# A change to a kernel

A Trainium2 kernel in Tile. Each change is traced through the code before it is run; then its result is given, and at the end why.

## The inputs

From the reference program:

~~~python
D_MODEL = 1024
BATCH = 1
SEQ = 1024
DEPTH = 2
CTX_LEN = 256
GRID_W = 64
N_MIXERS = 3
MIXER_POOL = 0
MIXER_ATTN = 1
MIXER_RET = 2
POOL_WINDOWS = (2, 4, 8, 16)
POOL_GROUP = D_MODEL // 4
ATTN_HEADS = 8
ATTN_KV_HEADS = 2
ATTN_HEAD_DIM = D_MODEL // ATTN_HEADS
ATTN_GROUP = ATTN_HEADS // ATTN_KV_HEADS
Q_BLOCK = 128
ROPE_THETA = 10000.0
RET_HEADS = 4
RET_DK = D_MODEL // RET_HEADS
RET_DV = 2 * D_MODEL // RET_HEADS
RET_CHUNK = 128
D_FF = 2816
CONV_WIDTH = 3
EPS = 1e-6
kernel_name = 'hybrid_pool_gqa_retention_convffn_dit'
_drawn_inputs = setup_inputs
def setup_inputs(seed: int = 0) -> dict:
    key = jax.random.key(seed)
    ks = jax.random.split(key, 22)
    n_pool, n_attn, n_ret = _layer_counts()
    d = D_MODEL
    def nrm(k, shape):
        return jax.random.normal(k, shape, jnp.float32)
    def w(k, shape, fan_in, gain=1.0):
        return nrm(k, shape) * (gain * fan_in ** -0.5)
    def ones_noise(k, shape):
        return 1.0 + 0.05 * nrm(k, shape)
    decay_base = jnp.asarray(np.log(2.0 ** (5 + np.arange(RET_HEADS)) - 1.0).astype(np.float32))
    return {
        'x': nrm(ks[0], (BATCH, SEQ, d)),
        'c': nrm(ks[1], (BATCH, d)),
        'ctx': nrm(ks[2], (BATCH, CTX_LEN, d)),
        'c_ctx': nrm(ks[3], (d,)),
        'ada_w': w(ks[4], (DEPTH, d, 6 * d), d, 0.5),
        'ada_b': 0.01 * nrm(ks[5], (DEPTH, 6 * d)),
        'norm_w': ones_noise(ks[6], (DEPTH, 2, d)),
        'pool_w': w(ks[7], (n_pool, 4, POOL_GROUP, POOL_GROUP), POOL_GROUP),
        'pool_b': 0.01 * nrm(ks[8], (n_pool, d)),
        'pool_scale': ones_noise(ks[9], (n_pool, d)),
        'attn_w_qkv': w(ks[10], (n_attn, d, (ATTN_HEADS + 2 * ATTN_KV_HEADS) * ATTN_HEAD_DIM), d),
        'attn_q_gain': ones_noise(ks[11], (n_attn, ATTN_HEAD_DIM)),
        'attn_k_gain': ones_noise(ks[12], (n_attn, ATTN_HEAD_DIM)),
        'attn_w_o': w(ks[13], (n_attn, ATTN_HEADS * ATTN_HEAD_DIM, d), ATTN_HEADS * ATTN_HEAD_DIM),
        'ret_w_in': w(ks[14], (n_ret, d, 2 * RET_HEADS * RET_DK + 2 * RET_HEADS * RET_DV), d),
        'ret_decay_logit': decay_base[None, None, :] + 0.1 * nrm(ks[15], (n_ret, 2, RET_HEADS)),
        'ret_gn_w': ones_noise(ks[16], (n_ret, RET_HEADS * RET_DV)),
        'ret_w_out': w(ks[17], (n_ret, RET_HEADS * RET_DV, d), RET_HEADS * RET_DV),
        'ffn_w_up': w(ks[18], (DEPTH, d, 2 * D_FF), d),
        'ffn_conv_w': w(ks[19], (DEPTH, CONV_WIDTH, 2 * D_FF), CONV_WIDTH),
        'ffn_conv_b': 0.01 * nrm(ks[20], (DEPTH, 2 * D_FF)),
        'ffn_w_down': w(ks[21], (DEPTH, D_FF, d), D_FF),
    }
def setup_inputs(seed=0):
    import zlib
    import numpy as np
    out = dict(_drawn_inputs(seed))
    spreads = {}
    factors = {'ctx': 8.0,
     'c_ctx': 3.441,
     'ada_b': 3.839,
     'pool_b': 8.0,
     'pool_scale': 3.914,
     'attn_q_gain': 8.0,
     'attn_k_gain': 8.0,
     'ffn_conv_b': 8.0}
    for name, (base, spread) in spreads.items():
        noise = np.random.default_rng([zlib.crc32(name.encode()), seed]).standard_normal(out[name].shape)
        drawn = base * np.exp(spread * noise) if base else spread * noise
        out[name] = __import__('jax').numpy.asarray(drawn.astype(out[name].dtype))
    for name, factor in factors.items():
        out[name] = (out[name] * factor).astype(out[name].dtype)
    return out
~~~

## The kernel

This version passes the check below. Parts that the changes do not touch are left out, as marked.

~~~python
from contextlib import ExitStack
import numpy as np
import concourse.bass as bass
import concourse.tile as tile
from concourse import mybir
from concourse.masks import make_identity
from concourse._compat import with_exitstack
F32 = mybir.dt.float32
F32R = mybir.dt.float32r
AF = mybir.ActivationFunctionType
ALU = mybir.AluOpType
AX = mybir.AxisListType
PSUM = bass.MemoryType.PSUM
DRAM = bass.MemoryType.DRAM
P = 128
D = 1024
KT = D // P
LAT = 1024
CTX = 256
TOK = LAT + CTX
NT = TOK // P
NLT = LAT // P
DFF = 2816
NJ = DFF // P
HEADS = 8
KVH = 2
HD = 128
EPS = 1e-6
GRID_W = 64
ROPE_THETA = 10000.0
WINDOWS = (2, 4, 8, 16)
SEGS = ((0, LAT), (LAT, CTX))
HEAP = 216
TM = 176
CH0 = ((0, 512), (512, 512), (1024, 256))
BAND = sum(P + w - 1 for w in WINDOWS)
BOFF = [sum(P + v - 1 for v in WINDOWS[:g]) for g in range(4)]
EOFF = [sum(v // 2 for v in WINDOWS[:g]) for g in range(4)]
EOFF += [sum(v // 2 for v in WINDOWS) + sum(v // 2 - 1 for v in WINDOWS[:g]) for g in range(4)]
EDGE = sum(v - 1 for v in WINDOWS)
CH1 = ((0, 512), (512, 512))
def _rope_table():
    pos = np.arange(LAT)
    axis = HD // 2
    inv = np.float32(ROPE_THETA) ** (-np.arange(0, axis, 2, dtype=np.float32) / np.float32(axis))
    row = (pos // GRID_W).astype(np.float32)[:, None] * inv
    col = (pos % GRID_W).astype(np.float32)[:, None] * inv
    t = np.concatenate([np.cos(row), np.cos(col), np.sin(row), np.sin(col)], axis=1)
    return np.ascontiguousarray(t.astype(np.float32))
# ... lines 50 to 55 left out
        def block(q, count):
            inside = (p >= q - h) & (p < q + h)
            return inside * (np.float32(1) / count.astype(np.float32)) - (p == q).astype(np.float32)
# ... lines 59 to 66 left out
def backbone(ctx: ExitStack, tc: tile.TileContext, io, out: bass.AP, dbg=None):
    nc = tc.nc
    x_in = io["x"].rearrange("b s d -> (b s) d")
    ctx_in = io["ctx"].rearrange("b s d -> (b s) d")
    ada_w = io["ada_w"]
    dram = ctx.enter_context(tc.tile_pool(name="dram", bufs=1, space=DRAM))
    x2_d = dram.tile([LAT, D], F32, name="x2_d")
    row_d = dram.tile([4, D], F32, name="row_d")
    nc.alloc_sbuf_tensor("arena", [P, HEAP * 256], F32)
    arena0 = nc.sbuf_base - HEAP * 1024
    cp = ctx.enter_context(tc.tile_pool(name="const", bufs=1))
    pp = ctx.enter_context(tc.tile_pool(name="psum", bufs=1, space=PSUM))
    ident = cp.tile([P, P], F32, name="ident")
    ones = cp.tile([P, 2, 32], F32, name="ones")
    c_t = cp.tile([P, KT, 32], F32, name="c_t")
    cols = cp.tile([P, 160], F32, name="cols")
    conv = [cp.tile([P, 4, 2 * NJ], F32, name=f"conv{l}") for l in range(2)]
    gain = cp.tile([P, 2, HD], F32, name="gain")
    mod = cp.tile([P, 2, 6, 2, KT], F32, name="mod")
    zs = cp.tile([P, KT, 2], F32, name="zs")
    mixa = cp.tile([P, 2, KT], F32, name="mixa")
    mixb = cp.tile([P, 2, KT], F32, name="mixb")
    st = cp.tile([P, 4, 16], F32, name="st")
    hs = cp.tile([P, 4, 4, 8], F32, name="hs")
    stt = cp.tile([P, 8, 4], F32, name="stt")
    placed = {}
    psum = pp.tile([P, 8 * 512], F32, name="psum")
    def at(kb, *shape, r=False):
        n, o = int(np.prod(shape)), int(round(kb * 1024))
        key = o, n, r
        if key not in placed:
            placed[key] = nc.alloc_sbuf_tensor_at(
                f"a{o}_{n}{'r' if r else ''}", [P, n], F32R if r else F32, offset=arena0 + o).ap()
        v = placed[key]
        if len(shape) == 2:
            v = v.rearrange("p (a b) -> p a b", b=shape[1])
        elif len(shape) == 3:
            v = v.rearrange("p (a b c) -> p a b c", b=shape[1], c=shape[2])
        return v
    class Ring:
        def __init__(self, items):
            self.items, self.n = list(items), 0
        def __call__(self):
            self.n += 1
            return self.items[(self.n - 1) % len(self.items)]
    def bank(b):
        return psum[:, b * 512 : (b + 1) * 512]
    tm_lat, tm_ctx = at(TM, NLT, D), at(TM + 4 * NLT, NT - NLT, D)
    def tm(i, *cut):
        v = tm_lat[:, i] if i < NLT else tm_ctx[:, i - NLT]
        return v[:, cut[0] : cut[1]] if cut else v
    def tm_pair(i):
        return tm_lat[:, i : i + 2] if i < NLT else tm_ctx
    make_identity(nc, ident)
    nc.gpsimd.memset(ones, 0.0)
    for s in range(2):
        nc.gpsimd.memset(ones[:, s, s : s + 1], 1.0)
    nc.gpsimd.memset(c_t, 0.0)
    def split(hi, lo, src, lo_eng=None):
        nc.scalar.copy(hi, src)
        (lo_eng or nc.gpsimd).tensor_tensor(out=lo, in0=src, in1=hi.bitcast(F32), op=ALU.subtract)
    def mm3(ps, lh, ll, rh, rl, first, last):
        nc.tensor.matmul(ps, lh, rh, start=first, stop=False)
        nc.tensor.matmul(ps, lh, rl, start=False, stop=False)
        nc.tensor.matmul(ps, ll, rh, start=False, stop=last)
    def rstd_a(ss, n_mean, m, r):
        nc.vector.tensor_scalar(out=m, in0=ss, scalar1=1.0 / n_mean, scalar2=EPS, op0=ALU.mult, op1=ALU.add)
        nc.scalar.activation(r, m, AF.Sqrt)
    def rstd_b(m, r, t):
        nc.vector.reciprocal(r, r)
        nc.vector.scalar_tensor_tensor(out=t, in0=m, scalar=-0.5, in1=r, op0=ALU.mult, op1=ALU.mult)
        nc.vector.tensor_tensor(out=t, in0=t, in1=r, op=ALU.mult)
        nc.vector.scalar_tensor_tensor(out=r, in0=t, scalar=1.5, in1=r, op0=ALU.add, op1=ALU.mult)
    def rstd_from(ss, n_mean, m, r, t):
        rstd_a(ss, n_mean, m, r)
        rstd_b(m, r, t)
    ctx.enter_context(tc.manual_schedule())
    todo = []
    def on(t, *fns):
        for fn in fns:
            todo.append((t, len(todo), fn))
    raw = Ring(at(160 + 4 * q, D) for q in range(4))
    dts = [(at(10 * k, TOK, r=True), at(10 * k + 5, TOK, r=True)) for k in range(KT)]
    pwl = [(at(80 + 16 * s, 4, 2, 256, r=True), at(88 + 16 * s, 4, 2, 256, r=True)) for s in range(2)]
    pwr = at(144, 4, 2, 256)
    bw = 2.125
    bands = [at(112 + bw * v, BAND) for v in range(3)]
    scaled = [at(112 + bw * (3 + i), BAND) for i in range(NT)]
    edges = at(139.75, EDGE)
    arow0 = Ring(at(140 + q, 256) for q in range(2))
    stage, ones_t = at(142, P), at(142.5, P)
    mixrow = [at(112 + 4 * s, D) for s in range(2)]
    xh2 = [at(o, D) for o in (120, 124, 128, 132, 136, 112, 116, 144, 96, 100)]
    ys = Ring(at(152 + 4 * q, D) for q in range(2))
    r0, r1 = at(152, P), at(152.5, P)
    rcc = at(155, P)
    rc = [at(153 + 0.5 * q, P) for q in range(4)]
    one = Ring(bank(b) for b in range(7))
    zero = at(156, 512, r=True)[0:1]
    nc.gpsimd.memset(at(158, 512)[0:1], 0.0)
    nc.scalar.copy(zero, at(158, 512)[0:1])
    nc.gpsimd.memset(ones_t, 1.0)
    nc.scalar.dma_start(rcc[0:8], io["c"].rearrange("b (k p) -> (b k) p", p=P))
    nc.scalar.dma_start(rcc[8:16], io["c_ctx"].rearrange("(k p) -> k p", p=P))
    for i in range(NT):
        src = x_in[i * P : (i + 1) * P] if i < NLT else ctx_in[(i - NLT) * P : (i - NLT + 1) * P]
        nc.sync.dma_start(tm(i), src)
        if i == 2:
            nc.sync.dma_start(bands[0], io["band"][:, 0:BAND])
            nc.sync.dma_start(edges, io["band"][:, BAND : BAND + EDGE])
    def rows_load():
        nc.scalar.dma_start(r0[0:48], ada_b_rows(io, 0))
        nc.scalar.dma_start(r0[48:80], io["norm_w"].rearrange("l s (k p) -> (l s k) p", p=P))
        nc.scalar.dma_start(r0[80:88], io["pool_b"].rearrange("l (k p) -> (l k) p", p=P))
        nc.scalar.dma_start(r0[88:96], io["pool_scale"].rearrange("l (k p) -> (l k) p", p=P))
    def rows_load2():
        nc.scalar.dma_start(r1[0:48], ada_b_rows(io, 1))
        for l in range(2):
            nc.scalar.dma_start(rc[2 * l][0:88], io["ffn_conv_w"][l, 0:2].rearrange("t (k p) -> (t k) p", p=P))
            nc.scalar.dma_start(rc[2 * l + 1][0:44], io["ffn_conv_w"][l, 2].rearrange("(k p) -> k p", p=P))
            nc.scalar.dma_start(rc[2 * l + 1][44:88], io["ffn_conv_b"][l].rearrange("(k p) -> k p", p=P))
        nc.scalar.dma_start(gain[:, 0], io["attn_q_gain"].partition_broadcast(P).rearrange("p a b -> p (a b)"))
        nc.scalar.dma_start(gain[:, 1], io["attn_k_gain"].partition_broadcast(P).rearrange("p a b -> p (a b)"))
    loads, loaded = [], {}
    units0 = (1, 2, 0, 4, 3, 5)
    def ada_in(n):
        u, k = units0[n // KT], n % KT
        loaded["a", n] = raw()
        nc.sync.dma_start(loaded["a", n], ada_w[0, k * P : (k + 1) * P, u * D : (u + 1) * D])
    def pw_in():
        for g in range(4):
            nc.sync.dma_start(pwr[:, g], io["pool_w"][0, g].rearrange("(k p) c -> p k c", p=P))
    def pump():
        if loads:
            loads.pop(0)()
    adab = [cols[:, 16:64], cols[:, 112:160]]
    normw = cols[:, 64:96].rearrange("p (l s k) -> p l s k", l=2, s=2)
    poolb = cols[:, 96:104]
    poolscale = cols[:, 104:112]
    def rows_in(src, a, b):
        pt, n = one(), b - a
        nc.tensor.transpose(pt[:, 0:n], src[0:n], ident[0:n, 0:n])
        nc.vector.tensor_copy(cols[:, a:b], pt[:, 0:n])
    def silu_c():
        nc.scalar.activation(c_t[:, :, 0], cols[:, 0:8], AF.Silu)
        nc.scalar.activation(c_t[:, :, 1], cols[:, 8:16], AF.Silu)
    def rows_in2():
        pt = bank(6)
        nc.tensor.transpose(pt[:, 0:48], r1[0:48], ident[0:48, 0:48])
        nc.vector.tensor_copy(cols[:, 112:160], pt[:, 0:48])
        for l in range(2):
            pt = bank(6)
            nc.tensor.transpose(pt[:, 0:88], rc[2 * l][0:88], ident[0:88, 0:88])
            nc.tensor.transpose(pt[:, 88:176], rc[2 * l + 1][0:88], ident[0:88, 0:88])
            nc.vector.tensor_copy(conv[l], pt[:, 0:176].rearrange("p (t k) -> p t k", t=4))
    def to_row(src, n, r, ps, stg):
        nc.tensor.transpose(ps[0 : n * KT, 0:P], src, ident)
        nc.vector.tensor_copy(stg[0 : n * KT], ps[0 : n * KT, 0:P])
        nc.sync.dma_start(row_d[r : r + n].rearrange("s (k p) -> (s k) p", p=P), stg[0 : n * KT])
    def row_in(dst, r):
        nc.sync.dma_start(dst, row_d[r : r + 1].partition_broadcast(P).rearrange("p a b -> p (a b)"))
    def ada_mm(n):
        wt, k, ps = loaded.pop(("a", n)), n % KT, bank(7)[:, 0:256]
        for j in range(4):
            nc.tensor.matmul(
                ps[32 * j : 32 * j + 32], c_t[:, k, :], wt[:, j * 256 : (j + 1) * 256],
                start=k == 0, stop=k == KT - 1, tile_position=(0, 32 * j))
        pump()
    def ada_out(u, pt):
        row = arow0()
        nc.vector.tensor_copy(row, bank(7)[:, 0:256])
        for b in range(2):
            nc.tensor.transpose(pt[:, b * P : (b + 1) * P], row[:, b * P : (b + 1) * P], ident)
        ptv = pt[:, 0:256].rearrange("p (b j r) -> p b j r", b=2, j=4)
        bias = adab[0][:, u * 8 : u * 8 + 8].rearrange("p (j b) -> p b j", b=2)
        for s in range(2):
            nc.vector.tensor_tensor(
                out=mod[:, 0, u, s].rearrange("p (j b) -> p b j", b=2), in0=ptv[:, :, :, s], in1=bias, op=ALU.add)
    def scale_cols(l, sub, streams):
        for s in range(streams):
            m = mod[:, l, 3 * sub + 1, s]
            nc.vector.scalar_tensor_tensor(
                out=m, in0=m, scalar=1.0, in1=normw[:, l, sub], op0=ALU.add, op1=ALU.mult)
    ss, mm_, rs, tt_ = (st[:, q, 0:NT] for q in range(4))
    def square(i, out_, on_act):
        if on_act:
            nc.scalar.activation(out_, tm(i), AF.Square, accum_out=ss[:, i : i + 1])
        else:
            nc.vector.scalar_tensor_tensor(
                out=out_, in0=tm(i), scalar=1.0, in1=tm(i), op0=ALU.mult, op1=ALU.mult, accum_out=ss[:, i : i + 1])
    def rstd_of(a, b):
        rstd_from(ss[:, a:b], D, mm_[:, a:b], rs[:, a:b], tt_[:, a:b])
    def make_bands():
        o = 0
        for v in (1, 2):
            nc.gpsimd.tensor_copy(bands[v], bands[0])
            for g, w in enumerate(WINDOWS):
                n = w // 2 if v == 1 else w // 2 - 1
                q = BOFF[g] + (w // 2 - 1 if v == 1 else P)
                if n:
                    nc.gpsimd.tensor_copy(bands[v][:, q : q + n], edges[:, o : o + n])
                o += n
    def scale_band(i):
        v = 1 if i in (0, NLT) else 2 if i in (NLT - 1, NT - 1) else 0
        nc.vector.tensor_scalar(out=scaled[i], in0=bands[v], scalar1=rs[:, i : i + 1], scalar2=1.0,
                                op0=ALU.mult, op1=ALU.mult)
    def window(kt, o, n):
        g = kt // 2
        w = WINDOWS[g]
        so, sn = next((a, m) for a, m in SEGS if a <= o < a + m)
        tiles = list(range(o // P, (o + n) // P))
        tiles += [i for i in (tiles[0] - 1, tiles[-1] + 1) if so <= i * P < so + sn]
        parts = []
        for i in tiles:
            first = i * P - w // 2 + 1
            a, b = max(first, o), min(i * P + P + w // 2, o + n)
            if a < b:
                parts.append((i, a, b, BOFF[g] - first))
        ps = one()
        nc.tensor.matmul(ps[:, 0:n], zero[:, 0:P], zero[:, 0:n], start=True, stop=False)
        for q, (i, a, b, sh) in enumerate(parts):
            nc.tensor.matmul(ps[:, a - o : b - o], tm(i, kt * P, (kt + 1) * P), scaled[i][:, a + sh : b + sh],
                             start=False, stop=q == len(parts) - 1)
        hi, lo = (d[:, o : o + n] for d in dts[kt])
        split(hi, lo, ps[:, 0:n], nc.vector)
    def fold_scale(s, kt):
        g, b = divmod(kt, 2)
        hi, lo, a = pwl[s][0][:, g, b], pwl[s][1][:, g, b], mod[:, 0, 1, s, kt : kt + 1]
        nc.scalar.activation(hi, pwr[:, g, b], AF.Copy, scale=a)
        nc.vector.scalar_tensor_tensor(out=lo, in0=pwr[:, g, b], scalar=a, in1=hi.bitcast(F32),
                                       op0=ALU.mult, op1=ALU.subtract)
    pairs = Ring(psum[:, q * D : (q + 1) * D] for q in range(3))
    def mix_cols():
        for s in range(2):
            nc.vector.tensor_tensor(out=mixa[:, s], in0=mod[:, 0, 2, s], in1=poolscale, op=ALU.mult)
    def mix_row(s):
        y = ys()
        nc.vector.tensor_tensor(
            out=y.rearrange("p (k c) -> p k c", k=KT), in0=ident[:, None].broadcast_to([P, KT, P]),
            in1=mixa[:, s, :, None].broadcast_to([P, KT, P]), op=ALU.mult)
        for c in (0, 512):
            nc.tensor.matmul(bank(6), ones_t, y[:, c : c + 512], start=True, stop=True)
            nc.scalar.copy(mixrow[s][:, c : c + 512], bank(6))
    def mix(i):
        s = int(i >= NLT)
        ps = pairs()
        for g in range(4):
            for b in range(2):
                hi, lo = (d[:, i * P : (i + 1) * P] for d in dts[2 * g + b])
                mm3(ps[:, g * 256 : (g + 1) * 256], hi, lo, pwl[s][0][:, g, b], pwl[s][1][:, g, b], b == 0, b == 1)
        mixps[i] = ps
    mixps = {}
    def mix_out(i, eng):
        y = ys()
        nc.vector.tensor_tensor(out=y, in0=mixps.pop(i), in1=mixrow[int(i >= NLT)], op=ALU.mult)
        eng.tensor_tensor(out=tm(i), in0=tm(i), in1=y, op=ALU.add)
    def shift_cols(ps):
        for s in range(2):
            sh = mod[:, 0, 0, s]
            for g, w in enumerate(WINDOWS):
                k2 = slice(2 * g, 2 * g + 2)
                nc.vector.tensor_scalar(out=zs[:, k2, s], in0=sh[:, k2], scalar1=float(w), scalar2=1.0 / w,
                                        op0=ALU.mult, op1=ALU.mult)
            nc.vector.tensor_tensor(out=zs[:, :, s], in0=zs[:, :, s], in1=sh, op=ALU.subtract)
        for g in range(4):
            for oc in range(2):
                k = 2 * g + oc
                for b in range(2):
                    nc.tensor.matmul(ps[:, 2 * k : 2 * k + 2], pwr[:, g, b, oc * P : (oc + 1) * P], zs[:, 2 * g + b],
                                     start=b == 0, stop=b == 1)
        psv = ps[:, 0 : 2 * KT].rearrange("p (k s) -> p k s", s=2)
        for s in range(2):
            nc.vector.tensor_tensor(out=mixb[:, s], in0=psv[:, :, s], in1=poolb, op=ALU.add)
            nc.vector.tensor_tensor(out=mixb[:, s], in0=mixb[:, s], in1=mixa[:, s], op=ALU.mult)
    brow = [at(144 + 4 * s, D) for s in range(2)]
    def add_bias(i, eng):
        eng.tensor_tensor(out=tm(i), in0=tm(i), in1=brow[int(i >= NLT)], op=ALU.add)
    def square2(i):
        square(i, xh2[i], True)
    def norm2(i):
        nc.vector.tensor_scalar(out=xh2[i], in0=tm(i), scalar1=rs[:, i : i + 1], scalar2=None, op0=ALU.mult)
    def arrive(n):
        return 21 + 1.64 * (n + 1) + 3.4 * (n >= KT)
    loads += [lambda n=n: ada_in(n) for n in range(5 * KT)]
    loads[KT] = lambda: (pw_in(), ada_in(KT))
    for _ in range(4):
        pump()
    rows_load()
    on(5, lambda: rows_in(rcc, 0, 16), silu_c)
    on(26, lambda: rows_in(r0, 16, 112))
    on(20, rows_load2)
    on(8, make_bands)
    on(42, rows_in2)
    junk = Ring(at(64 + 4 * q, D) for q in range(4))
    for i in range(NT):
        on(4 + 1.65 * i, lambda i=i: square(i, junk(), i % 3 < 2))
    on(12.4, lambda: rstd_of(0, 5))
    on(20.8, lambda: rstd_of(5, NT))
    for i in range(NT):
        on(14 if i < 5 else 22, lambda i=i: scale_band(i))
    for c, (o, n) in enumerate(CH0):
        for kt in range(KT):
            on((16, 25.5, 34)[c] + kt * (1.05, 1.05, 0.55)[c], lambda kt=kt, o=o, n=n: window(kt, o, n))
    for n in range(5 * KT):
        on(arrive(n), lambda n=n: ada_mm(n))
    for q, u in enumerate(units0[:5]):
        on(arrive(KT * q + 7) + 0.1, lambda u=u, q=q: ada_out(u, bank(6) if q else one()))
    on(arrive(7) + 0.2, lambda: scale_cols(0, 0, 2))
    for s in range(2):
        for kt in range(KT):
            on(39 + 3.2 * s + 0.4 * kt, lambda s=s, kt=kt: fold_scale(s, kt))
    t = arrive(15) + 0.2
    on(t, mix_cols, lambda: mix_row(0))
    on(t + 12, lambda: mix_row(1))
    t = arrive(23) + 0.2
    on(t, lambda: shift_cols(bank(6)), lambda: to_row(mixb, 2, 0, bank(6), stage))
    on(t + 0.1, lambda: [row_in(brow[s], s) for s in range(2)])
    on(arrive(31) + 0.2, lambda: scale_cols(0, 1, 2))
    for i in range(NT):
        t = 44 + 4.1 * i
        on(t, lambda i=i: mix(i))
        on(max(t + 3, arrive(15) + 3.5 + 2.4 * i), lambda i=i: mix_out(i, nc.gpsimd))
        on(73 + i if i < 4 else max(78 + i, t + 6), lambda i=i: add_bias(i, nc.vector))
        on(74 + i if i < 4 else max(81 + i, t + 9), lambda i=i: square2(i))
        if i < 4:
            on(81, lambda i=i: norm2(i))
    on(79, lambda: rstd_of(0, 4))
    h2 = {0: (at(0, KT, 512, r=True), at(16, KT, 512, r=True)),
          512: (at(32, KT, 512, r=True), at(48, KT, 512, r=True)),
          LAT: (at(64, KT, CTX, r=True), at(72, KT, CTX, r=True))}
    hfr = Ring(at(152 + 2 * q, 512) for q in range(4))
    last = NJ - 1
    T3 = 0.648
    def ps_up(half, o, n):
        a = half * LAT + o if o < LAT else 2 * LAT + half * CTX + o - LAT
        return psum[:, a : a + n]
    class Ffn:
        def __init__(self, l, h, chunks, segs, raws, wups, wdns, ctx_fold, g_slots, cs, smalls):
            self.l, self.h, self.chunks, self.segs = l, h, chunks, segs
            self.T = sum(n for _, n in chunks)
            self.raws, self.wups, self.wdns, self.ctx_fold = raws, wups, wdns, ctx_fold
            self.g_slots, self.cs, self.small = g_slots, cs, smalls
            self.w_up = io["ffn_w_up"][l].rearrange("(k p) f -> p k f", p=P)
            self.raw, self.wd, self.g, self.c = {}, {}, {}, {}
            self.all_steps = [(half, o, n, k) for half in range(2) for o, n in chunks for k in range(KT)]
        def load(self, j, part):
            wt = self.raws()
            if part < 2:
                c = part * DFF + j * P
                nc.sync.dma_start(wt.rearrange("p (k f) -> p k f", k=KT), self.w_up[:, :, c : c + P])
            else:
                nc.sync.dma_start(wt, io["ffn_w_down"][self.l, j * P : (j + 1) * P])
            self.raw[j, part] = wt
        def split_up(self, j, half):
            split(*self.wups[half], self.raw.pop((j, half)).rearrange("p (k f) -> p k f", k=KT))
        def fold(self, j):
            wt = self.raw[j, 2]
            if self.ctx_fold is not None:
                nc.gpsimd.tensor_tensor(out=self.ctx_fold, in0=wt, in1=self.g2[1], op=ALU.mult)
            nc.gpsimd.tensor_tensor(out=wt, in0=wt, in1=self.g2[0], op=ALU.mult)
        def split_down(self, j, slot=None):
            sl = slot or self.wdns()
            split(*sl[0], self.raw.pop((j, 2)))
            if self.ctx_fold is not None:
                split(*sl[1], self.ctx_fold)
            self.wd[j] = sl
        def up(self, half, o, n, k):
            hh, hlo = self.h[o]
            wh, wl = self.wups[half]
            mm3(ps_up(half, o, n), wh[:, k], wl[:, k], hh[:, k], hlo[:, k], k == 0, k == KT - 1)
        def unit(self, j, i, half):
            gh, gl = self.g[j]
            wh, wl = self.wd[j][int(i >= NLT)]
            ps = self.small()
            c = half * 512
            mm3(ps, gh[:, i * P : (i + 1) * P], gl[:, i * P : (i + 1) * P], wh[:, c : c + 512], wl[:, c : c + 512],
                True, True)
            y = tm(i, c, c + 512)
            nc.vector.tensor_tensor(out=y, in0=y, in1=ps, op=ALU.add)
        def ident(self, j, half, a, b):
            cv, f = conv[self.l], half * NJ + j
            nc.scalar.activation(self.cs[half][:, a:b], ps_up(half, a, b - a), AF.Identity,
                                 scale=cv[:, 1, f : f + 1], bias=cv[:, 3, f : f + 1])
        def taps(self, j, half, a, b):
            cv, f = conv[self.l], half * NJ + j
            so, sn = next((o, n) for o, n in self.segs if o <= a < o + n)
            c = self.cs[half]
            def tap(t, lo, hi, d):
                nc.vector.scalar_tensor_tensor(
                    out=c[:, lo:hi], in0=ps_up(half, lo + d, hi - lo), scalar=cv[:, t, f : f + 1],
                    in1=c[:, lo:hi], op0=ALU.mult, op1=ALU.add)
            return [lambda: tap(0, max(a, so + 1), b, -1), lambda: tap(2, a, min(b, so + sn - 1), 1)]
        def silu(self, a, b):
            nc.scalar.activation(self.cs[0][:, a:b], self.cs[0][:, a:b], AF.Silu)
        def gate(self, j, a, b):
            c0, c1 = (c[:, a:b] for c in self.cs)
            nc.vector.tensor_tensor(out=c0, in0=c0, in1=c1, op=ALU.mult)
            gh, gl = self.g[j]
            split(gh[:, a:b], gl[:, a:b], c0, nc.vector)
        def conv_all(self, j, half):
            for so, sn in self.segs:
                self.ident(j, half, so, so + sn)
            return [op for so, sn in self.segs for op in self.taps(j, half, so, so + sn)]
        def conv_b(self, j, single):
            ops = self.conv_all(j, 1)
            if single and j + 1 < last:
                self.split_down(j)
            for op in ops:
                op()
            self.g[j] = self.g_slots()
            self.gate(j, 0, self.T)
        def units_of(self, j, first=()):
            tiles = list(first) + [i for i in range(self.T // P) if i not in first]
            return [(j, i, half) for i in tiles for half in range(2)]
        def block(self, j, steps, acts, units, lag):
            done = 0
            for si, s in enumerate(steps):
                self.up(*s)
                for a in acts.get(si, ()):
                    a()
                want = len(units) * max(0, si + 1 - lag) // (len(steps) - lag)
                while done < want:
                    self.unit(*units[done])
                    done += 1
        def steady(self, j, steps, units, lag, pops, side, single):
            n = len(steps)
            mid = n // 2
            acts = {}
            def add(si, fn):
                acts.setdefault(si, []).append(fn)
            add(0, lambda: self.load(j + 1, 0))
            if j:
                add(6, lambda: self.split_up(j, 1))
            add(mid, lambda: [self.load(j + 1, p) for p in (1, 2)])
            add(mid + 2, lambda: self.fold(j))
            if not single:
                add(mid + 5, lambda: self.split_down(j))
            used = 1 + max(si for si, st_ in enumerate(steps) if st_[0] == 0)
            add(max(mid + 8, used), lambda: self.split_up(j + 1, 0))
            def conv_a():
                ops = self.conv_all(j, 0)
                gap = max(1, (n - mid - 4) // (len(ops) + 1))
                for q, op in enumerate(ops):
                    add(mid + 1 + gap * (q + 1), op)
                add(mid + 2 + gap * len(ops), lambda: self.silu(0, self.T))
            if j:
                add(mid - 1, conv_a)
            for p in pops:
                add(p, lambda: side and side.pop(0)())
            self.block(j, steps, acts, units, lag)
            if not j:
# ... lines 518 to 520 left out
            self.conv_b(j, single)
    def hl(kb, *shape):
        n = int(np.prod(shape)) / 256
        return at(kb, *shape, r=True), at(kb + n, *shape, r=True)
    f0 = Ffn(0, h2, CH0, SEGS, raw, (hl(80, KT, P), hl(88, KT, P)), Ring([(hl(96, D), hl(104, D))]), at(156, D),
             Ring([hl(112, TOK)]), (at(122, TOK), at(127, TOK)), Ring(bank(b) for b in (5, 6, 7)))
    def play(pe, acts):
        acts = sorted(acts, key=lambda a: a[0])
        t = n = 0
        for dur, fn in pe:
            while n < len(acts) and acts[n][0] <= t + 1e-6:
                acts[n][1]()
                n += 1
            fn()
            t += dur
        for _, fn in acts[n:]:
            fn()
    def span(pe):
        return sum(d for d, _ in pe)
    def ups(f, half, o):
        n = next(n for a, n in f.chunks if a == o)
        return [(T3 * n / 512, lambda k=k: f.up(half, o, n, k)) for k in range(KT)]
    def unit_items(f, us):
        return [(T3, lambda u=u: f.unit(*u)) for u in us]
    def zip_items(a, b):
        return [x for p in zip(a, b) for x in p]
    def conv_acts(f, j, half, a, b, t):
        tp_ = f.taps(j, half, a, b)
        r = [(t, lambda: f.ident(j, half, a, b)), (t + 0.7, tp_[0]), (t + 1.3, tp_[1])]
        if half == 0:
            r.append((t + 2.0, lambda: f.silu(a, b)))
        return r
    co, ce = LAT, 511
    f0.raws, f0.g[0] = raw, f0.g_slots()
    loads += [lambda p=p: f0.load(0, p) for p in range(2)]
    loads += [lambda n=n: ada_in(n) for n in range(5 * KT, 6 * KT)]
    loads += [lambda: f0.load(0, 2)] + [lambda p=p: f0.load(1, p) for p in range(3)]
    for _, _, fn in sorted(todo, key=lambda e: e[:2]):
        fn()
    if dbg is not None:
        for i in range(NT):
            nc.sync.dma_start(dbg[0, i * P : (i + 1) * P], tm(i))
    turn_no = [0]
    def turn_h2(o, n, kt, banks):
        pt = banks()
        a = o // P
        for q in range(n // P):
            nc.tensor.transpose(pt[:, q * P : (q + 1) * P], xh2[a + q][:, kt * P : (kt + 1) * P], ident)
        s = 0 if o < LAT else 1
        sc, sh = mod[:, 0, 4, s, kt : kt + 1], mod[:, 0, 3, s, kt : kt + 1]
        hi, lo = (h[:, kt] for h in h2[o])
        f = hfr()[:, 0:n]
        nc.vector.tensor_scalar(out=f, in0=pt[:, 0:n], scalar1=sc, scalar2=sh, op0=ALU.mult, op1=ALU.add)
        nc.scalar.activation(hi, pt[:, 0:n], AF.Identity, scale=sc, bias=sh)
        eng = nc.gpsimd if turn_no[0] % 2 else nc.vector
        eng.tensor_tensor(out=lo, in0=f, in1=hi.bitcast(F32), op=ALU.subtract)
        turn_no[0] += 1
    def split_first(part):
        f0.split_up(0, part)
        pump()
    def ada_last(k):
        ada_mm(5 * KT + k)
        if k == KT - 1:
            ada_out(5, bank(7)[:, 256:512])
            to_row(mod[:, 0, 5], 2, 0, bank(7), stage)
            for s in range(2):
                row_in(g2rows[s], s)
    tp = Ring(bank(b) for b in (5, 6, 7))
    g2rows = [at(148 + 4 * s, D) for s in range(2)]
    f0.g2 = g2rows
    t3, t2 = Ring(bank(b) for b in (5, 6, 3)), Ring(bank(b) for b in (5, 6))
    turns = [(0.44, lambda kt=kt, o=o: turn_h2(o, 512, kt, t3)) for o in (0, 512) for kt in range(KT)]
    turns += [(0.22, lambda kt=kt: turn_h2(co, CTX, kt, t2)) for kt in range(KT)]
    ada5 = [(0.5, lambda k=k: ada_last(k)) for k in range(KT)]
    order = ups(f0, 0, 0) + ups(f0, 1, 0) + ups(f0, 0, 512) + ups(f0, 0, co) + ups(f0, 1, 512) + ups(f0, 1, co)
    pe = turns[:3]
    for n, item in enumerate(order):
        pe += [item] + turns[n + 3 : n + 4]
        if n % 2 and n >= 11:
            pe += ada5[(n - 11) // 2 : (n - 9) // 2]
    acts = [(0, lambda: split_first(0)), (0, lambda: split_first(1))]
    acts += [(0.1, lambda: rstd_of(4, NT))] + [(i - 2, lambda i=i: norm2(i)) for i in range(4, NT)]
    acts += conv_acts(f0, 0, 0, 0, ce, 12) + conv_acts(f0, 0, 1, 0, ce, 21)
    acts += conv_acts(f0, 0, 0, ce, LAT, 29) + conv_acts(f0, 0, 0, co, TOK, 33)
# ... lines 605 to 613 left out
    def ada_load(n):
        if n < len(ada_list):
            u, k = ada_list[n]
            nc.sync.dma_start(arow[n % 2], ada_w[1, k * P : (k + 1) * P, u * D : (u + 1) * D])
    def ada_op(n):
        u, k = ada_list[n]
        streams = 2 if u < 2 else 1
        ops = []
        for s in range(streams):
            acc = accs[s if streams == 2 else u % 2]
            def op(s=s, acc=acc):
                cc, wt = c_t[:, k, s : s + 1], arow[n % 2]
                if k == 0:
                    nc.vector.tensor_scalar(out=acc, in0=wt, scalar1=cc, scalar2=None, op0=ALU.mult)
                else:
                    nc.vector.scalar_tensor_tensor(out=acc, in0=wt, scalar=cc, in1=acc, op0=ALU.mult, op1=ALU.add)
                if s == streams - 1:
                    ada_load(n + 2)
            ops.append(op)
        if k == KT - 1:
            ops += ada_reduce(u, streams)
        return ops
    def ada_reduce(u, streams):
        av = [accs[s if streams == 2 else u % 2] for s in range(streams)]
        row = av[0][:, 0:256]
        bias = adab[1][:, u * 8 : u * 8 + 8].rearrange("p (j b) -> p b j", b=2)
        def add_up():
            ps = f0.small()[:, 0:256]
            for s, acc in enumerate(av):
                for j in range(4):
                    nc.tensor.matmul(
                        ps[32 * j : 32 * j + 32], ones[:, s], acc[:, j * 256 : (j + 1) * 256],
                        start=s == 0, stop=s == streams - 1, tile_position=(0, 32 * j))
            nc.vector.tensor_copy(row, ps)
        def turn():
# ... lines 649 to 652 left out
            for s in range(streams):
                nc.vector.tensor_tensor(out=mod[:, 1, u, s].rearrange("p (j b) -> p b j", b=2), in0=ptv[:, :, :, s],
                                        in1=bias, op=ALU.add)
            if u in (1, 4):
                scale_cols(1, u // 3, streams)
        ops = [add_up, turn]
        if u in rows:
            ops.append(lambda: to_row(mod[:, 1, u, 0], 1, rows[u], f0.small(), av[0][:, 256 : 256 + P]))
        return ops
    for n in range(len(ada_list)):
        side += ada_op(n)
# ... lines 664 to 668 left out
    NQKV = (HEADS + 2 * KVH) * HD
    w_qkv = io["attn_w_qkv"][0].rearrange("(k p) f -> p k f", p=P)
    wq = {2: hl(0, KT, 512), 0: hl(32, KT, 512), 1: (at(80, KT, 512, r=True), at(64, KT, 512, r=True))}
    h1s = [hl(148, KT, P), hl(96, KT, P)]
    xh_, xf_ = at(104, D), at(108, D)
    kth, ktl = hl(112, KVH, TOK)
    NH = HEADS + KVH
# ... lines 676 to 680 left out
    def wq_load(cg, q):
        wt = raw().rearrange("p (k f) -> p k f", k=2)
        nc.sync.dma_start(wt, w_qkv[:, 2 * q : 2 * q + 2, cg * 512 : (cg + 1) * 512])
        wraws[cg, q] = wt
    def wq_split(cg, q, eng=None):
        hi, lo = (w[:, 2 * q : 2 * q + 2] for w in wq[cg])
        split(hi, lo, wraws.pop((cg, q)), eng)
    def stream(i):
        return int(i >= NLT)
    def norm_a(i, xh):
        nc.scalar.activation(xh, tm(i), AF.Square, accum_out=st[:, 0, i : i + 1])
        rstd_a(st[:, 0, i : i + 1], D, st[:, 1, i : i + 1], st[:, 2, i : i + 1])
    def norm_b(i, xh):
        rstd_b(st[:, 1, i : i + 1], st[:, 2, i : i + 1], st[:, 3, i : i + 1])
        nc.scalar.activation(xh, tm(i), AF.Copy, scale=st[:, 2, i : i + 1])
# ... lines 696 to 711 left out
    def prep_a(i):
        if i < NLT:
            nc.sync.dma_start(x2_d[i * P : (i + 1) * P], tm(i))
        if dbg is not None:
            nc.sync.dma_start(dbg[1, i * P : (i + 1) * P], tm(i))
        norm_a(i, xh_)
    def rope_in(i):
        nc.sync.dma_start(css[i % 2].rearrange("p a b -> p (a b)"), io["rope"][i * P : (i + 1) * P])
    def prep_s(i):
        norm_b(i, xh_)
    def prep_b(i, on_act=False):
        turn_tile(i, 1, 0, xh_, xf_, *h1s[i % 2], tp, on_act)
    mmb = Ring(bank(b) for b in (4, 0, 1, 2, 3))
    def project(i, cg, bank_=None):
# ... lines 726 to 728 left out
        ps = []
        def mm(k):
            if not k:
                ps.append(mmb() if bank_ is None else bank_)
            mm3(ps[0], hh[:, k], hlo[:, k], wh[:, k], wl[:, k], k == 0, k == KT - 1)
        def evac():
            if cg < 2:
                nc.scalar.copy(qk[:, 4 * cg : 4 * cg + 4].rearrange("p h d -> p (h d)"), ps[0])
            else:
                nc.scalar.copy(qk[:, HEADS:NH].rearrange("p h d -> p (h d)"), ps[0][:, 0:256])
                nc.scalar.copy(vlat[:, i] if i < NLT else vc[:, i - NLT], ps[0][:, 256:512])
        return [(T3, lambda k=k: mm(k)) for k in range(KT)] + [(0, evac)]
    def shape_qk(i, which, part):
        lat = i < NLT
        h0, h1 = (0, HEADS) if which == "q" else (HEADS, NH)
# ... lines 744 to 773 left out
    def turn_q(i, banks):
        for hf in range(2):
            pt = banks()
            for q in range(4):
                nc.tensor.transpose(pt[:, q * P : (q + 1) * P], qks[i % 2][:, 4 * hf + q], ident)
            nc.scalar.copy(tm(i, hf * 512, (hf + 1) * 512), pt)
    def turn_k(i):
        pt = tp()
        for q in range(KVH):
            nc.tensor.transpose(pt[:, q * P : (q + 1) * P], qks[i % 2][:, HEADS + q], ident)
        kv_ = pt[:, 0 : KVH * P].rearrange("p (h t) -> p h t", h=KVH)
        split(kth[:, :, i * P : (i + 1) * P], ktl[:, :, i * P : (i + 1) * P], kv_, nc.vector)
# ... lines 786 to 788 left out
    f0.g[last] = hl(64, TOK)
    def shape_acts(i, which, *times):
        n = 3 if i < NLT else 2
        return [(t, lambda p=p: shape_qk(i, which, p)) for p, t in enumerate(times[:n])]
# ... lines 793 to 819 left out
        more = i + 1 < NLT
# ... lines 821 to 846 left out
    NHG = HEADS // KVH
    NU = NLT * KVH
# ... lines 849 to 856 left out
    def q_split(u):
        i, kv = divmod(u, KVH)
        qh, ql = qsp1 if u == 1 else qsp[u % 2]
        split(qh, ql, tm(i, kv * 512, (kv + 1) * 512).rearrange("p (h t) -> p h t", h=NHG))
    def score(u, h):
        i, kv = divmod(u, KVH)
        qh, ql = qsp1 if u == 1 else qsp[u % 2]
        par = h % 2
        parts = ((0, 512), (512, 512), (1024, 256)) if par == 0 else ((256, 512), (768, 512), (0, 256))
        if not u:
            parts = sorted(parts, key=lambda c: (c[0] < LAT <= c[0] + c[1], c[0]))
        for o, n in parts:
            mm3(psum[:, par * TOK + o : par * TOK + o + n], qh[:, h], ql[:, h],
                kth[:, kv, o : o + n], ktl[:, kv, o : o + n], True, True)
    def soft_max(u, h):
        par = h % 2
        pb, s_ = probs[(4 * u + h) % len(probs)], stt[:, 4 * (u % 2) + h]
        nc.vector.tensor_scalar(out=pb, in0=psum[:, par * TOK : (par + 1) * TOK], scalar1=-1.0, scalar2=None,
                                op0=ALU.mult, op1=ALU.min, accum_out=s_[:, 0:1])
    def soft_exp(u, h):
        pb, s_ = probs[(4 * u + h) % len(probs)], stt[:, 4 * (u % 2) + h]
        nc.scalar.activation(pb, pb, AF.Exp, scale=-1.0, bias=s_[:, 0:1], accum_out=s_[:, 1:2])
    def soft_div(u, h):
        pb, s_ = probs[(4 * u + h) % len(probs)], stt[:, 4 * (u % 2) + h]
        nc.vector.reciprocal(s_[:, 2:3], s_[:, 1:2])
        nc.gpsimd.tensor_scalar(out=pb, in0=pb, scalar1=s_[:, 2:3], scalar2=1.0, op0=ALU.mult, op1=ALU.mult)
    turned = {}
    def turn_p(n):
        u, k = divmod(n, NT)
        pt = ptb()
        for h in range(NHG):
            nc.tensor.transpose(pt[:, h * P : (h + 1) * P], probs[(4 * u + h) % len(probs)][:, k * P : (k + 1) * P], ident)
        turned[n] = pts()
        split(*turned[n], pt, nc.vector)
    def pv(n):
        u, k = divmod(n, NT)
        i, kv = divmod(u, KVH)
        ph, pl = turned.pop(n)
        mm3(bank(7), vh[:, k, kv * HD : (kv + 1) * HD], vl[:, k, kv * HD : (kv + 1) * HD], ph, pl, k == 0, k == NT - 1)
        if k == NT - 1:
            nc.scalar.copy(tm(i, kv * 512, (kv + 1) * 512), bank(7))
    wos = {}
    def wo_load(k):
        wos[k] = woraw()
        nc.sync.dma_start(wos[k], io["attn_w_o"][0, k * P : (k + 1) * P])
    def wo_split(k):
        split(woh[:, k], wol[:, k], wos.pop(k))
    def v_split(a, b, src):
        split(vh[:, a:b], vl[:, a:b], src, nc.vector)
    LOOK = 3
    TS, TT = 2.5 * T3, 0.44
# ... lines 908 to 919 left out
    NTOT = NU * NT
# ... lines 921 to 967 left out
    def out_split(i):
        split(*osp[i % 2], tm(i).rearrange("p (h t) -> p h t", h=KT))
    def out_half(i, half):
        oh, ol = osp[i % 2]
        ps = mmb()
        c = half * 512
        for k in range(KT):
            mm3(ps, oh[:, k], ol[:, k], woh[:, k, c : c + 512], wol[:, k, c : c + 512], k == 0, k == KT - 1)
        v = tm(i, c, c + 512)
        nc.vector.tensor_tensor(out=v, in0=ps, in1=grow[:, c : c + 512], op=ALU.mult)
        nc.vector.tensor_tensor(out=v, in0=v, in1=xr[:, c : c + 512], op=ALU.add)
    def turn3(i):
        hi, lo = (h[:, :, (i % 4) * P : (i % 4 + 1) * P] for h in h3[i // 4 * 512])
        turn_tile(i, 1, 1, xh_, xf_, hi, lo, tp)
    def xr_load(i):
        nc.sync.dma_start(xr, x2_d[i * P : (i + 1) * P])
# ... lines 984 to 1005 left out
    f1.raws = Ring(at(o, D) for o in (96, 100, 140, 144))
# ... lines 1007 to 1029 left out
    play(pe, acts)
def ada_b_rows(io, l):
    return io["ada_b"][l].rearrange("(k p) -> k p", p=P)
_INS = ["x", "c", "ctx", "c_ctx", "ada_w", "ada_b", "norm_w", "pool_w", "pool_b", "pool_scale",
        "attn_w_qkv", "attn_q_gain", "attn_k_gain", "attn_w_o",
        "ffn_w_up", "ffn_conv_w", "ffn_conv_b", "ffn_w_down"]
def kernel(**inputs):
# ... lines 1037 to 1042 left out
    arrays, io = {}, {}
    for name, a in given.items():
        arrays[f"in_{name}_dram"] = a
        io[name] = nc.dram_tensor(f"in_{name}_dram", a.shape, mybir.dt.from_np(a.dtype), kind="ExternalInput").ap()
    out = nc.dram_tensor("out_0_dram", (1, LAT, D), F32, kind="ExternalOutput").ap()
# ... lines 1048 to 1052 left out
~~~

## The check

Each version is built for the chip and then run in the instruction-level simulator with its race detector on. The run must end, and the outputs must be finite and agree with the reference within bounds. A version can fail by a data race, a semaphore race, a deadlock, NaN or inf, wrong values, a read of memory that it has not written, or a refusal by the build. The simulator fills memory that was never written with NaN and refuses most reads of bytes that still belong to an earlier tile. Tile gives a tile its slot at its first write; tiles of one tag take their slots in the order in which the code first writes them, while other ready work may be reordered; a deadlock over slots is found when the kernel is built.

## Change 1, to the kernel above

~~~diff
--- before.py
+++ after.py
@@ -156,7 +156,7 @@
     arow0 = Ring(at(140 + q, 256) for q in range(2))
     stage, ones_t = at(142, P), at(142.5, P)
     mixrow = [at(112 + 4 * s, D) for s in range(2)]
-    xh2 = [at(o, D) for o in (120, 124, 128, 132, 136, 112, 116, 144, 96, 100)]
+    xh2 = [at(o, D) for o in (120, 124, 128, 132, 96, 100, 104, 108, 136, 116)]
     ys = Ring(at(152 + 4 * q, D) for q in range(2))
     r0, r1 = at(152, P), at(152.5, P)
     rcc = at(155, P)
@@ -166,39 +166,51 @@
     nc.gpsimd.memset(at(158, 512)[0:1], 0.0)
     nc.scalar.copy(zero, at(158, 512)[0:1])
     nc.gpsimd.memset(ones_t, 1.0)
-    nc.scalar.dma_start(rcc[0:8], io["c"].rearrange("b (k p) -> (b k) p", p=P))
-    nc.scalar.dma_start(rcc[8:16], io["c_ctx"].rearrange("(k p) -> k p", p=P))
     for i in range(NT):
         src = x_in[i * P : (i + 1) * P] if i < NLT else ctx_in[(i - NLT) * P : (i - NLT + 1) * P]
         nc.sync.dma_start(tm(i), src)
         if i == 2:
             nc.sync.dma_start(bands[0], io["band"][:, 0:BAND])
             nc.sync.dma_start(edges, io["band"][:, BAND : BAND + EDGE])
+        if i == 4:
+            nc.sync.dma_start(rcc[0:8], io["c"].rearrange("b (k p) -> (b k) p", p=P))
+            nc.sync.dma_start(rcc[8:16], io["c_ctx"].rearrange("(k p) -> k p", p=P))
     def rows_load():
-        nc.scalar.dma_start(r0[0:48], ada_b_rows(io, 0))
-        nc.scalar.dma_start(r0[48:80], io["norm_w"].rearrange("l s (k p) -> (l s k) p", p=P))
-        nc.scalar.dma_start(r0[80:88], io["pool_b"].rearrange("l (k p) -> (l k) p", p=P))
-        nc.scalar.dma_start(r0[88:96], io["pool_scale"].rearrange("l (k p) -> (l k) p", p=P))
+        nc.sync.dma_start(r0[0:48], ada_b_rows(io, 0))
+        nc.sync.dma_start(r0[48:80], io["norm_w"].rearrange("l s (k p) -> (l s k) p", p=P))
+        nc.sync.dma_start(r0[80:88], io["pool_b"].rearrange("l (k p) -> (l k) p", p=P))
+        nc.sync.dma_start(r0[88:96], io["pool_scale"].rearrange("l (k p) -> (l k) p", p=P))
     def rows_load2():
-        nc.scalar.dma_start(r1[0:48], ada_b_rows(io, 1))
+        nc.sync.dma_start(r1[0:48], ada_b_rows(io, 1))
         for l in range(2):
-            nc.scalar.dma_start(rc[2 * l][0:88], io["ffn_conv_w"][l, 0:2].rearrange("t (k p) -> (t k) p", p=P))
-            nc.scalar.dma_start(rc[2 * l + 1][0:44], io["ffn_conv_w"][l, 2].rearrange("(k p) -> k p", p=P))
-            nc.scalar.dma_start(rc[2 * l + 1][44:88], io["ffn_conv_b"][l].rearrange("(k p) -> k p", p=P))
-        nc.scalar.dma_start(gain[:, 0], io["attn_q_gain"].partition_broadcast(P).rearrange("p a b -> p (a b)"))
-        nc.scalar.dma_start(gain[:, 1], io["attn_k_gain"].partition_broadcast(P).rearrange("p a b -> p (a b)"))
-    loads, loaded = [], {}
+            nc.sync.dma_start(rc[2 * l][0:88], io["ffn_conv_w"][l, 0:2].rearrange("t (k p) -> (t k) p", p=P))
+            nc.sync.dma_start(rc[2 * l + 1][0:44], io["ffn_conv_w"][l, 2].rearrange("(k p) -> k p", p=P))
+            nc.sync.dma_start(rc[2 * l + 1][44:88], io["ffn_conv_b"][l].rearrange("(k p) -> k p", p=P))
+        nc.sync.dma_start(gain[:, 0], io["attn_q_gain"].partition_broadcast(P).rearrange("p a b -> p (a b)"))
+        nc.sync.dma_start(gain[:, 1], io["attn_k_gain"].partition_broadcast(P).rearrange("p a b -> p (a b)"))
+    loads, loaded, used = [], {}, set()
     units0 = (1, 2, 0, 4, 3, 5)
-    def ada_in(n):
-        u, k = units0[n // KT], n % KT
-        loaded["a", n] = raw()
-        nc.sync.dma_start(loaded["a", n], ada_w[0, k * P : (k + 1) * P, u * D : (u + 1) * D])
+    tenant = {}
+    def queue(key, kb, fn):
+        loads.append((tenant.get(kb), fn))
+        tenant[kb] = key
+    def pump(key=None):
+        used.add(key)
+        while loads and loads[0][0] in used:
+            loads.pop(0)[1]()
+    def queue_ada(n, kb):
+        def fn():
+            u, k = units0[n // KT], n % KT
+            loaded[n] = at(kb, D)
+            nc.sync.dma_start(loaded[n], ada_w[0, k * P : (k + 1) * P, u * D : (u + 1) * D])
+            if n == KT - 1:
+                pw_in()
+            if n == KT + 1:
+                rows_load2()
+        queue(n, kb, fn)
     def pw_in():
         for g in range(4):
             nc.sync.dma_start(pwr[:, g], io["pool_w"][0, g].rearrange("(k p) c -> p k c", p=P))
-    def pump():
-        if loads:
-            loads.pop(0)()
     adab = [cols[:, 16:64], cols[:, 112:160]]
     normw = cols[:, 64:96].rearrange("p (l s k) -> p l s k", l=2, s=2)
     poolb = cols[:, 96:104]
@@ -226,12 +238,12 @@
     def row_in(dst, r):
         nc.sync.dma_start(dst, row_d[r : r + 1].partition_broadcast(P).rearrange("p a b -> p (a b)"))
     def ada_mm(n):
-        wt, k, ps = loaded.pop(("a", n)), n % KT, bank(7)[:, 0:256]
+        wt, k, ps = loaded.pop(n), n % KT, bank(7)[:, 0:256]
         for j in range(4):
             nc.tensor.matmul(
                 ps[32 * j : 32 * j + 32], c_t[:, k, :], wt[:, j * 256 : (j + 1) * 256],
                 start=k == 0, stop=k == KT - 1, tile_position=(0, 32 * j))
-        pump()
+        pump(n)
     def ada_out(u, pt):
         row = arow0()
         nc.vector.tensor_copy(row, bank(7)[:, 0:256])
@@ -346,27 +358,28 @@
     def norm2(i):
         nc.vector.tensor_scalar(out=xh2[i], in0=tm(i), scalar1=rs[:, i : i + 1], scalar2=None, op0=ALU.mult)
     def arrive(n):
-        return 21 + 1.64 * (n + 1) + 3.4 * (n >= KT)
-    loads += [lambda n=n: ada_in(n) for n in range(5 * KT)]
-    loads[KT] = lambda: (pw_in(), ada_in(KT))
-    for _ in range(4):
-        pump()
+        return 20.9 + 1.46 * n + 3 * (n >= KT)
+    raw_kb, early, late = (160, 164, 168, 172), (96, 100, 104, 108), (120, 124, 128, 132)
+    tenant.update({kb: "windows" for kb in late})
+    for n in range(5 * KT):
+        more = early if n < 2 * KT else late if n < 4 * KT else raw_kb
+        queue_ada(n, (raw_kb + more)[n % 8])
     rows_load()
-    on(5, lambda: rows_in(rcc, 0, 16), silu_c)
+    on(7, lambda: rows_in(rcc, 0, 16), silu_c)
     on(26, lambda: rows_in(r0, 16, 112))
-    on(20, rows_load2)
+    on(42, rows_in2)
     on(8, make_bands)
-    on(42, rows_in2)
     junk = Ring(at(64 + 4 * q, D) for q in range(4))
     for i in range(NT):
-        on(4 + 1.65 * i, lambda i=i: square(i, junk(), i % 3 < 2))
-    on(12.4, lambda: rstd_of(0, 5))
-    on(20.8, lambda: rstd_of(5, NT))
+        on(5 + 1.46 * i, lambda i=i: square(i, junk(), i % 3 < 2))
+    on(12.8, lambda: rstd_of(0, 5))
+    on(20.5, lambda: rstd_of(5, NT))
     for i in range(NT):
-        on(14 if i < 5 else 22, lambda i=i: scale_band(i))
+        on(15 if i < 5 else 22.5, lambda i=i: scale_band(i))
     for c, (o, n) in enumerate(CH0):
         for kt in range(KT):
-            on((16, 25.5, 34)[c] + kt * (1.05, 1.05, 0.55)[c], lambda kt=kt, o=o, n=n: window(kt, o, n))
+            on((15.8, 25, 38)[c] + kt * (1.15, 1.6, 0.7)[c], lambda kt=kt, o=o, n=n: window(kt, o, n))
+    on(44, lambda: pump("windows"))
     for n in range(5 * KT):
         on(arrive(n), lambda n=n: ada_mm(n))
     for q, u in enumerate(units0[:5]):
@@ -374,23 +387,25 @@
     on(arrive(7) + 0.2, lambda: scale_cols(0, 0, 2))
     for s in range(2):
         for kt in range(KT):
-            on(39 + 3.2 * s + 0.4 * kt, lambda s=s, kt=kt: fold_scale(s, kt))
+            on((33.5, 48)[s] + 0.4 * kt, lambda s=s, kt=kt: fold_scale(s, kt))
     t = arrive(15) + 0.2
     on(t, mix_cols, lambda: mix_row(0))
-    on(t + 12, lambda: mix_row(1))
+    on(54, lambda: mix_row(1))
     t = arrive(23) + 0.2
     on(t, lambda: shift_cols(bank(6)), lambda: to_row(mixb, 2, 0, bank(6), stage))
     on(t + 0.1, lambda: [row_in(brow[s], s) for s in range(2)])
     on(arrive(31) + 0.2, lambda: scale_cols(0, 1, 2))
-    for i in range(NT):
-        t = 44 + 4.1 * i
+    for n, i in enumerate((0, 1, 2, 3, 8, 9, 4, 5, 6, 7)):
+        t = 44 + 3.3 * n
         on(t, lambda i=i: mix(i))
-        on(max(t + 3, arrive(15) + 3.5 + 2.4 * i), lambda i=i: mix_out(i, nc.gpsimd))
-        on(73 + i if i < 4 else max(78 + i, t + 6), lambda i=i: add_bias(i, nc.vector))
-        on(74 + i if i < 4 else max(81 + i, t + 9), lambda i=i: square2(i))
+        t = max(t + 3, 50 + 2.4 * n)
+        on(t, lambda i=i: mix_out(i, nc.gpsimd))
+        t = max(t + 3.5, 68 + 1.2 * n)
+        on(t, lambda i=i: add_bias(i, nc.vector))
+        on(t + 2, lambda i=i: square2(i))
         if i < 4:
-            on(81, lambda i=i: norm2(i))
-    on(79, lambda: rstd_of(0, 4))
+            on(77, lambda i=i: norm2(i))
+    on(75, lambda: rstd_of(0, 4))
     h2 = {0: (at(0, KT, 512, r=True), at(16, KT, 512, r=True)),
           512: (at(32, KT, 512, r=True), at(48, KT, 512, r=True)),
           LAT: (at(64, KT, CTX, r=True), at(72, KT, CTX, r=True))}
@@ -409,8 +424,8 @@
             self.w_up = io["ffn_w_up"][l].rearrange("(k p) f -> p k f", p=P)
             self.raw, self.wd, self.g, self.c = {}, {}, {}, {}
             self.all_steps = [(half, o, n, k) for half in range(2) for o, n in chunks for k in range(KT)]
-        def load(self, j, part):
-            wt = self.raws()
+        def load(self, j, part, slot=None):
+            wt = self.raws() if slot is None else slot
             if part < 2:
                 c = part * DFF + j * P
                 nc.sync.dma_start(wt.rearrange("p (k f) -> p k f", k=KT), self.w_up[:, :, c : c + P])
@@ -551,10 +566,18 @@
             r.append((t + 2.0, lambda: f.silu(a, b)))
         return r
     co, ce = LAT, 511
-    f0.raws, f0.g[0] = raw, f0.g_slots()
-    loads += [lambda p=p: f0.load(0, p) for p in range(2)]
-    loads += [lambda n=n: ada_in(n) for n in range(5 * KT, 6 * KT)]
-    loads += [lambda: f0.load(0, 2)] + [lambda p=p: f0.load(1, p) for p in range(3)]
+    f0.g[0] = f0.g_slots()
+    def queue_ffn(j, part, kb):
+        queue((j, part, 0), kb, lambda: f0.load(j, part, at(kb, D)))
+    for p in range(2):
+        queue_ffn(0, p, raw_kb[p])
+    for n in range(5 * KT, 6 * KT):
+        queue_ada(n, raw_kb[(n + 2) % 4])
+    for n, (j, p) in enumerate(((0, 2), (1, 0), (1, 1), (1, 2))):
+        queue_ffn(j, p, raw_kb[(n + 2) % 4])
+    raw = Ring(at(kb, D) for kb in (168, 172, 160, 164))
+    f0.raws = raw
+    pump()
     for _, _, fn in sorted(todo, key=lambda e: e[:2]):
         fn()
     if dbg is not None:
@@ -577,7 +600,7 @@
         turn_no[0] += 1
     def split_first(part):
         f0.split_up(0, part)
-        pump()
+        pump((0, part, 0))
     def ada_last(k):
         ada_mm(5 * KT + k)
         if k == KT - 1:
~~~

### Trace

1. The diff in order.
   - `xh2` moves tiles 4 to 9 to 96, 100, 104, 108, 136, 116 KB.
   - The `rcc`, `rows_load` and `rows_load2` DMAs move from the scalar to the sync queue; `rcc` is loaded after tile 4.
   - `pump` becomes a gated queue: each load carries the key of the slot's former tenant (`tenant`, `used`). `queue_ada` has slots `raw_kb` 160–176, `early` 96–112 and `late` 120–136. `pw_in` and `rows_load2` ride on loads 7 and 9.
   - Times of squares, rstd, bands, windows, ada, folds and mixes change; the mix order becomes 0,1,2,3,8,9,4,5,6,7.
   - `Ffn.load` takes `slot`; the FFN preloads are queued; `raw` is rebuilt starting at 168.
   - `split_first` pumps `(0, part, 0)`.

2. Queue start. Does any load stall so that `loaded.pop(n)` finds nothing? `pump()` puts None into `used`. Loads 0–7 have slots 160..172, 96..108 and tenant None, so all eight issue. Load 8 has tenant 0 and issues at `ada_mm(0)` (time 20.9); load 15 issues after mm 7. `arrive(8)` is 35.58, so 8 is present. Load 16 (160) has tenant 8, and 19 has tenant 11, used at 39.96. Load 20 (slot 120) has tenant "windows", released at 44, while `ada_mm(20)` is at 53.1. Load 24 has tenant 16, used at 47.26; 28 has tenant 20. From 32 on `more` is `raw_kb`: 32 waits for 24, 36 (160) waits for 32. Each load precedes its read.

3. Queue end. (0,0) at 160 waits for 36; (0,1) at 164 for 37; 40 at 168 for 38; 41 at 172 for 39. All issue by the end of `todo`, so `split_first(0)` at the head of play finds `raw[(0,0)]`. Load 42 (160) waits for `(0,0,0)`, 43 for `(0,1,0)`; both keys are pumped after the split. Then 44 waits for 40, up to 47 for 43; (0,2) at 168 waits for 44, (1,0) 172 for 45, (1,1) 160 for 46, (1,2) 164 for 47. The new ring next hands out 168. The old ring had made 54 calls (40+2+8+4), and 54 mod 4 = 2 is also 168, so later loads land where they did.

4. Slot contents, early. Load 15 at 108 is read at `arrive(15)` = 45.8. `fold_scale(1, ·)`, writing `pwl[1]` 96–112, runs 48 to 50.8. No `early` slot is queued from n=16. It closes.

5. Slot contents, late. 120–136 holds `scaled` (118.375 to 139.625). Could a late load overwrite a band before a window reads it? The last window is at 38 + 0.7·7 = 42.9, and `pump("windows")` is at 44. The last late reader is `ada_mm(31)` at 69.16; mm 28 is at 64.78. `square2(0)` writes 120 at 68+2 = 70, `square2(3)` writes 132 at 73.6. It closes by program order, which the dependency tracking follows by address.

6. First phase order. `rows_in(rcc)` at 7 follows the DMA in code. Squares 0–4 end at 10.84, `rstd_of(0, 5)` is 12.8, bands 15, first window 15.8. Chunk 0 reads tiles 0–4, all scaled. Square 9 is at 18.14, `rstd_of(5, NT)` 20.5, bands 22.5, chunk 1 at 25. `rows_load2` issues at mm 1 (22.36), `rows_in2` reads at 42, and `ys` overwrites 152–160 only from `mix_row(0)` at 46.0. `rows_in(r0)` at 26 precedes `ada_out` at 31.22. Junk at 64–80 ends at 18.14; `dts[6]` is written from 22.7.

7. Folds and mix. `scale_cols(0, 0, 2)` is at 31.32 and `fold_scale(0, 0)` at 33.5; `pw_in` issued with load 7. `mix(0)` at 44 uses `pwl[0]`. `mix(8)` at 57.2 follows the folds ending at 50.8. `mixrow[1]` is made at 54; `mix_out(8)` is at 60.2. Pair ring: `mix` number 3 reuses pair 0 at 53.9, after `mix_out(0)` at 50; at the end number 9 (73.7) follows `mix_out` number 6 at 66.8. Windows stop at 42.9, so banks 0–5 are free. After that, bank 6 is used at 45.9, 46.0, 54, 57.58, 57.68, 69.26 and 80.94, each use complete within its callback.

8. Aliases of the new `xh2`. Does 116 destroy `mixrow[1]` (116–120)? Its last reader is `mix_out(9)` at 63.5; `square2(9)` is at 76. Tile 8 at 136–140 touches only finished bands and `edges`. Tiles 4–7 at 96–112 are squared from 77.2, after `mix(9)` at 60.5. `brow` is loaded at 57.78, after `shift_cols`, the last reader of `pwr`; `add_bias` starts at 68. `square2(3)` at 73.6 precedes `rstd_of(0, 4)` at 75, and `norm2` is at 77. The remaining tiles get `rstd_of(4, NT)` in play, after all squares (last 82.2).

9. Lifetimes into play. `f0.cs` is 122–132: the first `ident` at 12 writes 122–124, where tiles 0 and 1 lie. Turns 0–7 read tiles 0–3 and end with item 4, well before. `wups` at 80–96 follows `mix(7)`. `wdns` 96–112 now overlies tiles 4–7; formerly tiles 8 and 9, read by the later turns 16–23, lay at 96 and 100, so a first write there was already behind those turns, and the second half follows it in `split_down`.

10. Tile 9 at 116–120 meets `gl` of `g[0]` at 117–122. Turn 23 comes after item 20, near 24.9. Would `gate` run earlier? `conv_acts` holds no gate. The calls of `gate` for j=0 are in left-out lines, as are the addresses of `arow` and `accs` that might reach 136. A gate over all columns needs the last `ups`, items 32–47, after turn 23. A partial gate is not visible, so no fault is established.

11. Legality. The moved DMAs are plain HBM to SBUF on the sync queue, which the Trainium skill's DMA page lists for simple loads; shapes and dtypes are unchanged. SBUF growth is zero, since only arena offsets change. `queue_ffn` uses parameters for its lambda, so no late binding occurs; `fn` in `queue_ada` likewise. Nested functions reading `raw` see the rebuilt ring.

12. Weighing. Queue gating, slot reuse and reordering all close on printed times. The riskiest new access is the late load into `scaled` at 120–136, closed by `on(44, lambda: pump("windows"))` after the last window at 42.9. The residue is tile 9 against an unseen gate and tile 8 against unseen buffers. The forecast is a pass.

Verdict before the run: it passes the check (chance of passing: 87 in 100).

### Result

The version passed the check.

## Why change 1 passed

A near version read memory that it had not written, or went out of bounds:

~~~text
RuntimeError: Attempt to read data for sbuf tensor a138624_538_128 (id: 59) accessed memory that's potentially conflicting with
  - a135168_1024_140 (line 98, id: 71)
~~~

From that version to this one:

~~~diff
--- before.py
+++ after.py
@@ -157,5 +157,5 @@
     stage, ones_t = at(142, P), at(142.5, P)
     mixrow = [at(112 + 4 * s, D) for s in range(2)]
-    xh2 = [at(o, D) for o in (120, 124, 128, 132, 136, 112, 116, 144, 96, 100)]
+    xh2 = [at(o, D) for o in (120, 124, 128, 132, 96, 100, 104, 108, 136, 116)]
     ys = Ring(at(152 + 4 * q, D) for q in range(2))
     r0, r1 = at(152, P), at(152.5, P)
@@ -361,4 +361,5 @@
         return 20.9 + 1.46 * n + 3 * (n >= KT)
     raw_kb, early, late = (160, 164, 168, 172), (96, 100, 104, 108), (120, 124, 128, 132)
+    tenant.update({kb: "windows" for kb in late})
     for n in range(5 * KT):
         more = early if n < 2 * KT else late if n < 4 * KT else raw_kb
@@ -379,4 +380,5 @@
         for kt in range(KT):
             on((15.8, 25, 38)[c] + kt * (1.15, 1.6, 0.7)[c], lambda kt=kt, o=o, n=n: window(kt, o, n))
+    on(44, lambda: pump("windows"))
     for n in range(5 * KT):
         on(arrive(n), lambda n=n: ada_mm(n))
@@ -389,15 +391,15 @@
     t = arrive(15) + 0.2
     on(t, mix_cols, lambda: mix_row(0))
-    on(60, lambda: mix_row(1))
+    on(54, lambda: mix_row(1))
     t = arrive(23) + 0.2
     on(t, lambda: shift_cols(bank(6)), lambda: to_row(mixb, 2, 0, bank(6), stage))
     on(t + 0.1, lambda: [row_in(brow[s], s) for s in range(2)])
     on(arrive(31) + 0.2, lambda: scale_cols(0, 1, 2))
-    for i in range(NT):
-        t = 44 + 3.3 * i
+    for n, i in enumerate((0, 1, 2, 3, 8, 9, 4, 5, 6, 7)):
+        t = 44 + 3.3 * n
         on(t, lambda i=i: mix(i))
-        t = max(t + 3, 50 + 2.4 * i)
+        t = max(t + 3, 50 + 2.4 * n)
         on(t, lambda i=i: mix_out(i, nc.gpsimd))
-        t = max(t + 3.5, 66 + 1.2 * i)
+        t = max(t + 3.5, 68 + 1.2 * n)
         on(t, lambda i=i: add_bias(i, nc.vector))
         on(t + 2, lambda i=i: square2(i))
~~~

The tightest place is the reuse of 120–136 KB, where `scaled` lies, for the `late` adaptive-weight loads. `tenant.update({kb: "windows" for kb in late})` makes the queue stop at load 20, and `on(44, lambda: pump("windows"))` releases it after the last window at 38 + 7·0.7 = 42.9. Load 20 is not needed before `ada_mm(20)` at 53.1.

The near version lacks both lines, so loads 20 to 23 carry tenant None, which is always in `used`. `ada_mm(11)` at 39.96 releases load 19 and then 20 to 23 at once. The chunk 2 window for kt 3, at 40.1, comes later in program order and reads columns 130 to 259 of `scaled[8]`, of which load 23 overwrites columns 0 to 159; kt 4 to 7 read that band only beyond column 260.

The message fits exactly. `a138624_538` starts at 135.375 KB = 112 + 2.125·11, which is `scaled[8]` with `BAND` = 538. `a135168_1024` starts at 132 KB, the slot of load 23, and ends at byte 139264, inside that band. Both names are printed, so the pair of addresses is known; that load 23 is the writer (`xh2[3]` has the same address but is written only later) and that kt 3 makes the read are derived.

The deciding rule is the checker's: it refuses most reads of bytes that belong to another tile, and the window matmul's read of the band is one of them. Program order alone cannot help once the load is placed before the read.

The trace in hindsight. The forecast was right. Step 5 decided it, with step 2 for the queue: the late loads wait until 44, after the last window at 42.9, and step 12 named that line as the riskiest.

One step is false. Step 9 says the first ident writes "122-124, where tiles 0 and 1 lie"; it covers columns 0 to 510, so it ends at about 123.996 KB and touches only tile 0 (120–124); tile 1 starts at 124. The conclusion there is unaffected.

Steps 9 and 10 rested partly on left-out lines, the first `wdns` write and the gate for j=0. The pass settles, in the simulator, the doubts about tile 9 against the gate and tile 8 against unseen buffers; a chip run is not run.

To carry over. When a load queue reuses bytes whose earlier user is not itself a queued load, check that this user has a tenant key and that the key is released after its last read in program order; an unset tenant lets the load run as soon as it reaches the head.
